# A change to a kernel

A Trainium2 kernel in raw Bass. Each change is traced through the code before it is run; then its result is given, and at the end why.

## The inputs

From the reference program:

~~~python
D_MODEL = 1024
BATCH = 1
SEQ = 512
DEPTH = 1
HEAD_DIM = 64
ATTN_GROUPS = ((128, 1), (512, 4), (2048, 16))
ATTN_HEADS_PER_GROUP = 4
ATTN_HEADS = ATTN_HEADS_PER_GROUP * len(ATTN_GROUPS)
ATTN_WIDTH = ATTN_HEADS * HEAD_DIM
ATTN_OUT_WIDTH = ATTN_HEADS_PER_GROUP * HEAD_DIM
ATTN_BLOCK = 128
ROPE_THETA = 500000.0
ROPE_DIM = HEAD_DIM // 4
RWKV_HEADS = D_MODEL // HEAD_DIM
RWKV_WIDTH = RWKV_HEADS * HEAD_DIM
DECAY_LORA = 64
ICLR_LORA = 64
GATE_LORA = 128
D_FF = 4 * D_MODEL
NORM_EPS = 1e-6
GN_EPS = 64e-5
NEG_INF = -1e30
SPLITS = (ATTN_WIDTH, ATTN_WIDTH, ATTN_WIDTH,
          RWKV_WIDTH, RWKV_WIDTH, RWKV_WIDTH,
          DECAY_LORA, ICLR_LORA, GATE_LORA,
          D_MODEL, D_MODEL)
ATTN_QKV_WIDTH = 3 * ATTN_WIDTH
SHIFT_WIDTH = 3 * RWKV_WIDTH + DECAY_LORA + ICLR_LORA + GATE_LORA
IN_WIDTH = sum(SPLITS)
DEPTH_2 = 2
PLE_DIM = 256
Q_BLOCK = 128
EPS = 1e-6
MLA_HEADS = 8
MLA_Q_RANK = 256
MLA_KV_RANK = 128
MLA_NOPE = 64
MLA_ROPE = 32
def setup_inputs(seed=0):
    out = dict(first_inputs(seed))
    for name, value in second_inputs(seed + 1).items():
        if name != "x":
            out[name + "_2"] = value
    return out
def setup_inputs(seed=0):
    import zlib
    import numpy as np
    out = dict(_drawn_inputs(seed))
    spreads = {}
    factors = {'norm_ffn_pre': 3.283,
     'iclr_a0': 5.085,
     'gn_w': 3.936,
     'gn_b': 5.45,
     'g_q_lora_2': 8.0,
     'g_kv_lora_2': 6.906,
     'g_mla_q_2': 8.0,
     'g_mla_k_2': 8.0,
     'g_diff_q_2': 4.142,
     'g_diff_k_2': 4.327,
     'lam_q1_2': 3.19,
     'lam_q2_2': 8.0,
     'lam_k2_2': 4.911,
     'g_win_q_2': 8.0,
     'g_win_k_2': 8.0,
     'conv_b_2': 4.649,
     'g_ple_in_2': 5.987}
    for name, (base, spread) in spreads.items():
        noise = np.random.default_rng([zlib.crc32(name.encode()), seed]).standard_normal(out[name].shape)
        drawn = base * np.exp(spread * noise) if base else spread * noise
        out[name] = jnp.asarray(drawn.astype(out[name].dtype))
    for name, factor in factors.items():
        out[name] = (out[name] * factor).astype(out[name].dtype)
    return out
~~~

## The kernel

This version passes the check below. Parts that the changes do not touch are left out, as marked.

~~~python
from contextlib import ExitStack
import numpy as np
import concourse.bass as bass
from concourse import mybir
F32 = mybir.dt.float32
F32R = mybir.dt.float32r
I32 = mybir.dt.int32
ALU = mybir.AluOpType
ACT = mybir.ActivationFunctionType
AX = mybir.AxisListType.X
P = 128
T = 512
NQ = T // P
# ... lines 14 to 20 left out
AH, HD = 12, 64
# ... lines 22 to 29 left out
MH, NOPE, ROPE, MV = 8, 64, 32, 64
MQ = NOPE + ROPE
# ... lines 32 to 56 left out
def weight_plan():
# ... lines 58 to 61 left out
    def four(tag, tiles, k=KD, row=0):
# ... lines 63 to 112 left out
    for l in range(LAYERS):
# ... lines 114 to 126 left out
                plan.append(("uk", [tile_of("w_ukv_2", l, 0, (h + i) * P, cols=NOPE, at_col=i * NOPE) for i in range(2)]))
            for h in range(4 * half, 4 * half + 4):
                for t in range(2):
                    plan.append(("uq", [tile_of("w_uq_2", l, t * P, h * MQ, cols=MQ)]))
# ... lines 131 to 147 left out
        for t in range(KD):
            for n in range(4):
                plan.append(("dv", [tile_of("w_in_2", l, t * P, c0 + 1024 + n * P)]))
        gate(1, G_DIFF[0], KD - G_DIFF[0])
        branch(1)
        for n in range(4):
            for t in range(KD):
                plan.append(("sqk", [tile_of("w_in_2", l, t * P, c0 + 1536 + (n + 4 * m) * HD, cols=HD, at_col=m * HD)
# ... lines 156 to 184 left out
    while len(plan) % (RAW * TILES):
        plan.append(("pad", []))
    return plan
def param_columns():
    at, n = {}, 0
    for name, cols in [("c", 8), ("ada_b", 48), ("norm_mix_pre", 8), ("norm_mix_post", 8), ("norm_ffn_pre", 8),
                       ("norm_ffn_post", 8), ("shift_mu", 26), ("decay_w0", 8), ("iclr_a0", 8), ("k_k", 8),
                       ("k_a", 8), ("r_k", 8), ("gn_w", 8), ("gn_b", 8)]:
        at[name] = n
        n += cols
    for name, cols in [("g_mix_2", 8), ("g_q_lora_2", 2), ("g_kv_lora_2", 1), ("g_mla_q_2", 1), ("g_mla_k_2", 1),
# ... lines 196 to 198 left out
        for l in range(LAYERS):
            at[name, l] = n
            n += cols
# ... lines 202 to 252 left out
    for at, d in ((M_MOD4, 4), (M_MOD16, 16)):
# ... lines 254 to 257 left out
class Signals:
    def __init__(self, nc, ctx):
        self.nc, self.ctx, self.of = nc, ctx, {}
    def __getitem__(self, name):
        if name not in self.of:
            self.of[name] = self.ctx.enter_context(self.nc.semaphore(name))
        return self.of[name]
class Counts:
    def __init__(self, eng, sem, step):
        self.eng, self.sem, self.last = eng, sem, step
# ... lines 268 to 272 left out
    def up(self, name):
        self.raised[name] = self.raised.get(name, 0) + 1
        self.last = name
        return 1
    def own(self):
        return self.value(self.last, self.raised[self.last])
    def due(self, name, n=1):
        self.seen[name] = self.seen.get(name, 0) + n
        return self.value(name, self.seen[name])
# ... lines 282 to 296 left out
            for name in now:
                d = now[name] - was.get(name, 0)
                assert d == self.per.get(name, 0), (name, d)
                now[name] += (self.n - 1) * d
def heads_of_first_block(i, h):
    return [(h, max(i - 1, 0), M_NEAR + 256 - (min(i, 1) + 1) * P),
            (GH + h, 0, M_MOD4 + (3 - i) * P),
            (2 * GH + h, 0, M_MOD16 + (3 - i) * P)]
class Buffers:
# ... lines 306 to 312 stand in the diff
        self.x = sb("x", [P, KD, T])
        self.h_hi, self.h_lo = sb("h_hi", [P, KD, T], F32R), sb("h_lo", [P, KD, T], F32R)
        with nc.sbuf_tensor("plain", [P, 2 * KD + 8, T], F32) as plain:
            self.plain = plain
        split = sb("split", [P, 2 * KD + 8, T], F32R)
        self.o_hi, self.o_lo = split[:, 0:KD], split[:, KD:2 * KD]
        self.s_hi, self.s_lo = split[:, 2 * KD:2 * KD + 4], split[:, 2 * KD + 4:]
        self.const = sb("const", [P, C_END])
        self.par = sb("par", [P, ncols])
# ... lines 322 to 327 left out
        self.psum = {"a": ctx.enter_context(nc.psum_tensor("psum_a", [P, BANKS, T], F32)),
                     "d": ctx.enter_context(nc.psum_tensor("psum_d", [P, BANKS, T], F32))}
        c = self.const
        self.ident, self.ones = c[:, C_IDENT:C_IDENT + P], c[:, C_ONES:C_ONES + P]
# ... lines 332 to 370 left out
        self.L_M, self.L_Q, self.L_K = art(0, 8), art(8, 4), art(12, 4)
# ... lines 372 to 377 left out
        self.L_KRQ, self.L_ROWS = self.plain[:, 2 * KD + 3], (art(2, 2), self.L_E6[:, 0:2])
# ... lines 379 to 383 left out
        self.L_HQ, self.L_VT = art(24, 8), ar(30)
# ... lines 385 to 389 left out
    def ar(self, at, n=1, width=None):
        w = width if width is not None else n * T
# ... lines 392 to 394 left out
    def pc(self, name, k=0, l=None):
        at = (self.cols[name] if l is None else self.cols[name, l]) + k
        return self.par[:, at:at + 1]
    def pcs(self, name, n, l=None):
        at = self.cols[name] if l is None else self.cols[name, l]
        return self.par[:, at:at + n]
def gate_bank(b, l, n):
    return b.psum["d"][:, (b.first_gate[l] + n) % BANKS]
# ... lines 403 to 409 left out
        self.ring, self.n, self.ps, self.full, self.free = ring, n, ps, full, free
# ... lines 411 to 413 left out
        self.b, self.plan, self.at, self.old_block = b, plan, 0, False
# ... lines 415 to 417 left out
        self.input = self.output = None
# ... lines 419 to 441 left out
        self.at = t + n
# ... lines 443 to 460 left out
        pe.eng.matmul(dst, wh, lo(t), start=False, stop=False)
        m = pe.eng.matmul(dst, wl, hi(t), start=False, stop=t == k - 1)
    return m
def pe_features(pe, ring, tag, act, k=KD, ready=None):
    tl = pe.tile(ring)
    pe.eng.wait_ge(tl.free, pe.emptied(tl))
    pe_product(pe, tl.ps, tag, *act, k, ready).then_inc(tl.full, pe.up("full_" + ring))
    return tl
def pe_four(pe, ring, tag, act, ready, k=KD, between=None):
    tiles = [pe.tile(ring) for _ in range(4)]
# ... lines 471 to 474 left out
        for tl in tiles:
# ... lines 476 to 488 left out
def pe_tokens(pe, ring, tag, n, act, k=KD, between=None):
    tiles = [pe.tile(ring) for _ in range(NQ)]
    pe.eng.wait_ge(tiles[-1].free, pe.emptied(tiles[-1]))
    for t in range(k):
# ... lines 493 to 497 left out
        for q in range(NQ):
# ... lines 499 to 505 left out
            if t == k - 1:
                m.then_inc(tiles[q].full, pe.up("full_" + ring))
    return tiles[-1]
def pe_plain(pe, ring, lhsT, rhs):
    tl = pe.tile(ring)
# ... lines 511 to 515 left out
    tl = pe.tile("a")
# ... lines 517 to 520 left out
def pe_spread(pe, cols, w, rows, ring="d"):
    tl = pe.tile(ring)
# ... lines 523 to 529 left out
def pe_unused(pe, n):
    n0 = pe.opened["a"]
    pe.eng.wait_ge(pe.sem["free_a"], pe.value("full_a", n0 + 1))
    for _ in range(n):
# ... lines 534 to 543 left out
def pe_norm_direct(pe, N):
    b, tiles = pe.b, [pe.tile("a") for _ in range(NQ)]
    pe.eng.wait_ge(tiles[-1].free, pe.emptied(tiles[-1]))
    after = pe.b.psum["d"][:, pe.opened["d"] % BANKS, 0:2 * P]
    pe.eng.wait_ge(pe.sem["free_d"], pe.value("full_d", pe.opened["d"] + 1))
    for t in range(KD):
        for _ in range(UNUSED[3]):
            pe.eng.matmul(after, b.ident, b.const[:, C_MASK4:C_MASK4 + 2 * P], start=True, stop=True)
        pe.eng.wait_ge(pe.sem["sq_direct"], pe.due("sq_direct"))
        for q, tl in enumerate(tiles):
# ... lines 554 to 559 left out
    tl = pe.tile("d")
    pe.eng.wait_ge(tl.free, pe.emptied(tl))
    for q in range(NQ):
        at = 188 + tiles[q].n % BANKS
# ... lines 564 to 574 left out
    tl = pe.tile("a")
# ... lines 576 to 581 left out
    for _ in range(n):
        pe_features(pe, "a", "gate2", of(pe.b.h_hi, pe.b.h_lo))
def halves_at(p, n_pairs, gates):
    n, at = 2 * gates, p - 1
    return (at + 1) * n // (n_pairs + 1) - at * n // (n_pairs + 1) if 0 <= at <= n_pairs else 0
def pe_gate_halves(pe, n):
    b = pe.b
    for _ in range(n):
        half, at = pe.gate_half, pe.at
        pe.gate_half = 1 - half
        cols = slice(half * T // 2, (half + 1) * T // 2)
        tl = pe.tile("a")
# ... lines 594 to 607 left out
    n_units, turned, tl = len(units), {}, None
# ... lines 609 to 655 left out
    tl = pe.tile("d")
# ... lines 657 to 690 left out
def step_of(n0, m, old, both, new, row, v, out, whole, pt, sink=None):
# ... lines 692 to 774 left out
def of(hi, lo, at=0):
    return (lambda t: hi[:, at + t, :]), (lambda t: lo[:, at + t, :])
# ... lines 777 to 782 left out
    tl = pe.tile("d")
# ... lines 784 to 792 left out
    b, tl = pe.b, pe.tile("d")
# ... lines 794 to 803 left out
def pe_rwkv_keys(pe, j):
    b = pe.b
    tiles = [pe.tile("a") for _ in range(2)]
    pe.eng.wait_ge(tiles[1].free, pe.emptied(tiles[1]))
# ... lines 808 to 810 left out
    for n, (w, x) in enumerate(((wh, b.s_hi), (wh, b.s_lo), (wl, b.s_hi))):
        for tl, r in zip(tiles, ROWS):
# ... lines 813 to 817 left out
class PePieces:
# ... lines 819 to 821 left out
    def part(self, n):
# ... lines 823 to 825 left out
        m = pe_product(pe, self.tile.ps, self.tag, *of(b.h_hi, b.h_lo), KD, None, part=range(self.t, self.t + n))
# ... lines 827 to 838 left out
ROWS = (slice(0, HD), slice(HD, P))
def block(t):
    return lambda v, row, out: t[ROWS[row], 2 * v + out]
def pe_units(pe, ring, *terms, width=HD):
    tiles = [pe.tile(ring) for _ in range(2)]
    pe.eng.wait_ge(tiles[1].free, pe.emptied(tiles[1]))
    for v in range(4):
        for k, (lhsT, rhs) in enumerate(terms):
            for n, (row, out) in enumerate(((0, 0), (1, 1), (0, 1), (1, 0))):
                m = pe.eng.matmul(tiles[row].ps[ROWS[out], v * width:(v + 1) * width], lhsT(v, row, out), rhs(v, row, out),
                                  start=k == 0, stop=k == len(terms) - 1)
                if k == len(terms) - 1 and v == 3 and n >= 2:
                    m.then_inc(tiles[row].full, pe.up("full_" + ring))
    return tiles[1]
def pe_own_rows(pe, ring, lhsT, rhs, chunks):
    tl = pe.tile(ring)
    pe.eng.wait_ge(tl.free, pe.emptied(tl))
    for c in chunks:
        for r in ROWS:
# ... lines 858 to 860 left out
class PeChain:
# ... lines 862 to 864 left out
    def inputs(self):
        pe, b = self.pe, self.b
        for tl in (self.turned, self.inverse, self.values):
            pe.eng.wait_ge(tl.free, pe.taken(tl))
        self.solved = pe_units(pe, "a", (block(b.R_TT), lambda v, row, out: b.R_AM[ROWS[row], 2 * v + out]), width=P)
    def maps(self):
# ... lines 871 to 873 left out
        pe_units(pe, "d", (G, lambda v, row, out: b.R_BL[ROWS[row], 2 * v + out]), width=P)
# ... lines 875 to 878 left out
    def step(self, c):
        pe, b = self.pe, self.b
        pe.eng.wait_ge(self.state.free, pe.taken(self.state))
        tl = self.state = pe.tile("d")
        pe.eng.wait_ge(tl.free, pe.emptied(tl))
        for r in ROWS:
# ... lines 885 to 891 left out
def pe_rwkv(pe, j, chain):
    b = pe.b
    H, AR = of(b.h_hi, b.h_lo), b.R_AR[j % 2]
# ... lines 895 to 897 left out
    pe_features(pe, "a", "g2", of(b.s_hi, b.s_lo, 1), 1)
# ... lines 899 to 905 left out
    pe_features(pe, "d", "branch", of(b.s_hi, b.s_lo, 2), 2)
# ... lines 907 to 938 left out
    for src in (b.R_V, b.R_BH, b.R_KH):
        turned = pe_turned(pe, [src[:, q * P:(q + 1) * P] for q in range(NQ)])
    pe_units(pe, "d", (B, R))
    maps = pe_units(pe, "d", (K, lambda v, row, out: AR[ROWS[row], 2 * v + out]), width=P)
    pe_own_rows(pe, "a", lambda r, c: AR[r, c, 0], lambda r, c: b.ident[r, r], range(8))
    pe.eng.wait_ge(normal.free, pe.taken(normal))
    inverse = pe_turned(pe, [b.R_TN[:, 2 * v:2 * v + 2].rearrange("p u t -> p (u t)") for v in range(4)])
    pe.eng.wait_ge(turned.free, pe.taken(turned))
    pe.eng.wait_ge(maps.free, pe.taken(maps))
    values = pe_units(pe, "a", (block(b.R_KA[:, :, 0]), block(b.R_VN)))
# ... lines 949 to 961 stand in the diff
    m.then_inc(tl.full, pe.up("full_a"))
def pe_head_spread(pe, rows, n, width):
    pe.eng.wait_ge(pe.sem["head_inv"], pe.due("head_inv"))
    tiles = [pe.tile("d") for _ in range(n)]
    pe.eng.wait_ge(tiles[-1].free, pe.emptied(tiles[-1]))
    for g, tl in enumerate(tiles):
        part = slice(32 * g, 32 * g + 32)
        pe.eng.matmul(tl.ps[0:width], pe.b.spread[part, 0:width], rows[part], start=True, stop=True)\
            .then_inc(tl.full, pe.up("full_d"))
def pe_heads(pe, tag, n, v_tag, v_n, spread_at, gates):
    b, H = pe.b, of(pe.b.h_hi, pe.b.h_lo)
    which = b.pair[:, HD - 16:HD + 16]
    for k in range(4):
        q_last = pe_features(pe, "a", tag, H)
    if n == 1:
        k_last = pe_features(pe, "a", tag, H)
    for k in range(n - 1):
        pe_features(pe, "a", tag, H)
    pe_head_sums(pe, q_last, which, [b.L_HQ[:, t] for t in range(4)])
    if n > 1:
        k_last = pe_features(pe, "a", tag, H)
    if v_n == 1:
        v = pe_features(pe, "a", v_tag, H)
        pe_head_spread(pe, b.L_ROWS[1][:, 0], 4, P)
        pe_head_sums(pe, k_last, which, [b.L_HQ[:, 4 + t] for t in range(n)])
        pe_gate(pe, gates)
        pe_head_spread(pe, b.L_ROWS[1][:, 1], n, P)
# ... lines 989 to 994 left out
    pe_head_spread(pe, b.L_ROWS[1][:, 0], 4, P)
    pe_head_sums(pe, k_last, which, [b.L_HQ[:, 4 + t] for t in range(n)])
    v = pe_tokens(pe, "a", v_tag, v_n, H, between={spread_at: lambda: pe_head_spread(pe, b.L_ROWS[1][:, 1], n, P)})
    pe.eng.wait_ge(pe.sem["heads_ready"], pe.due("heads_ready", 2))
    pe.eng.wait_ge(v.free, pe.taken(v))
def pe_mla_inputs(pe):
    b = pe.b
    c = pe_four(pe, "a", "c", of(b.h_hi, b.h_lo), "act_lo")
# ... lines 1003 to 1005 left out
    tl = pe.tile("a")
    pe.eng.wait_ge(tl.free, pe.emptied(tl))
    for g, tiles in enumerate(((0, 1), (2,))):
        for q in range(NQ):
            for i, t in enumerate(tiles):
                m = pe.eng.matmul(tl.ps[:, NQ * g + q:NQ * g + q + 1], b.L_CQ[:, t, q * P:(q + 1) * P], b.ones[:, 0:1],
                                  start=i == 0, stop=i == len(tiles) - 1)
    m.then_inc(tl.full, pe.up("full_a"))
    pe_gate(pe)
    pe.eng.wait_ge(pe.sem["norm_inv"], pe.due("norm_inv"))
    for g in range(2):
        pe_spread(pe, b.col[:, 8 + NQ * g:8 + NQ * (g + 1)], 1, P)
    pe_gate(pe)
    pe.eng.wait_ge(pe.sem["act_lo"], pe.due("act_lo", 3))
def pe_mla_heads(pe, half):
# ... lines 1021 to 1030 stand in the diff
        pe_plain(pe, "d", b.const[0:MQ, C_PERM2:C_PERM2 + MQ], b.L_Q[0:MQ, n])
    turned_queries(0)
    turned_queries(1)
    pe_head_sums(pe, tiles[3], ones, [b.L_HQ[0:MQ, n] for n in range(4)])
    pe_gate_halves(pe, G_MLA[0])
    pe_head_spread(pe, rows[:, 1], 4, MQ)
    turned_queries(2)
    turned_queries(3)
    pe_gate_halves(pe, G_MLA[0])
    pe.eng.wait_ge(pe.sem["query_std"], pe.due("query_std"))
    tl = pe.tile("d")
# ... lines 1042 to 1047 left out
def pe_branch(pe):
    b = pe.b
    for n in range(KD):
        pe_features(pe, "d", "branch2", of(b.o_hi, b.o_lo), BW // P, ready="act_lo" if n == 0 else None)
# ... lines 1052 to 1057 left out
def pe_layer(pe, l):
    b = pe.b
    H = of(b.h_hi, b.h_lo)
# ... lines 1061 to 1065 left out
    for half in range(2):
        pe_mla_heads(pe, half)
        if half == 0:
            pe.eng.wait_ge(pe.sem["lam_parts"], pe.due("lam_parts"))
            pe_plain(pe, "a", b.ones[0:HD], b.col[0:HD, 152:154])
# ... lines 1071 to 1083 left out
    for n in range(4, KD):
        pe_features(pe, "d", "out2", H)
    def ple(n):
        for _ in range(n):
            pe_features(pe, "a", "ple", of(b.s_hi, b.s_lo), 2)
# ... lines 1089 to 1094 left out
    def up(n_hidden):
        for n in range(2 * n_hidden):
            pe_features(pe, "a", "gate_up", H)
    def down(half, n_hidden):
        pe.eng.wait_ge(pe.sem["hid_lo"], pe.due("hid_lo", n_hidden))
        for n in range(KD):
            pe_features(pe, "d", "down2", of(b.o_hi, b.o_lo, G2 * half), n_hidden)
# ... lines 1102 to 1106 left out
    at, opened = pe.at, dict(pe.opened)
# ... lines 1108 to 1112 left out
    last = len(hidden_group(NG2 - 1))
# ... lines 1114 to 1116 left out
    b.first_gate.append(pe.opened["d"])
    pe_four(pe, "d", "pgate", H, "act_lo", between={5: lambda: pe_norm_sums(pe, b.N1), 7: lambda: pe_norm_spread(pe, "a")})
    for n in range(4, KD):
        pe_features(pe, "d", "pgate", H)
def pe_program(eng, sig, b, plan):
    pe = Pe(eng, sig, b, plan)
    H, O = of(b.h_hi, b.h_lo), of(b.o_hi, b.o_lo)
    pe.eng.wait_ge(pe.sem["c_silu"], pe.due("c_silu"))
    tl = pe.tile("d")
# ... lines 1126 to 1139 left out
    for n in range(4, 12):
        raws.append(pe_features(pe, "a", "qk", H))
# ... lines 1142 to 1155 left out
    for n in range(2):
        pe_features(pe, "a", "lora", H)
    pe_features(pe, "a", "rkv", H)
    pe.eng.wait_ge(pe.sem["act_lo"], pe.due("act_lo", 4))
    pe_rwkv_keys(pe, 0)
    pe_features(pe, "a", "rkv", H)
    pe_rwkv_length(pe)
    pe_features(pe, "a", "rkv", H)
# ... lines 1164 to 1166 left out
    pe_features(pe, "a", "gate", H)
    chain.inputs()
    pe_features(pe, "a", "gate", H)
    chain.maps()
    for first in (1, 4):
        tl = pe.tile("a")
# ... lines 1173 to 1179 left out
    tl = pe.tile("a")
# ... lines 1181 to 1186 left out
    for n in range(4, KD):
        pe_features(pe, "d", "branch", O)
# ... lines 1189 to 1193 left out
    def up():
        for n in range(4):
            pe_features(pe, "a", "up1", H)
# ... lines 1197 to 1202 left out
    at, opened = pe.at, dict(pe.opened)
# ... lines 1204 to 1215 left out
class Act(Counts):
    def __init__(self, eng, sem, b):
        super().__init__(eng, sem, "act_step")
# ... lines 1219 to 1223 left out
def act_square(a, N, k, t, src, src_ready=None):
# ... lines 1225 to 1230 left out
    a.eng.activation(N.sq[:, t % 2], src(t), ACT.Square).then_inc(a.sem["sq"], a.up("sq"))
    if t == k - 1:
        a.counts["sq_used"] = base + max(0, k - 2)
def act_squares(a, N, k, src, src_ready=None):
    for t in range(k):
        act_square(a, N, k, t, src, src_ready)
def act_norm_direct(a, N, src, width, dst, bias=None):
    b, base = a.b, a.counts.get("sq_read", 0)
    for t in range(KD):
# ... lines 1240 to 1243 left out
        a.eng.activation(N.sq[:, t % 2], src(t), ACT.Square).then_inc(a.sem["sq_direct"], a.up("sq_direct"))
# ... lines 1245 to 1249 left out
    a.eng.activation(b.col[:, 176:180], b.psum["a"][:, :, 0], ACT.Sqrt, bias=b.eps, scale=1.0 / width)\
        .then_inc(a.sem["act_step"], a.up("act_step"))
    a.eng.wait_ge(a.sem[a.last], a.own())
    a.eng.sem_inc(a.sem["std"], a.up("std"))
    for q in range(NQ):
        a.eng.sem_inc(a.sem["free_a"], a.up("free_a"))
    act_scaled(a, N, range(KD), dst, bias)
def act_root(a, width):
    a.eng.wait_ge(a.sem["full_a"], a.due("full_a"))
    a.eng.activation(a.b.col[:, 176:180], a.bank()[:, 0:NQ], ACT.Sqrt, bias=a.b.eps, scale=1.0 / width)\
        .then_inc(a.sem["free_a"], a.up("free_a"))
    a.eng.wait_ge(a.sem[a.last], a.own())
    a.eng.sem_inc(a.sem["std"], a.up("std"))
def act_norm(a, N, k, src, width, dst=None, bias=None, src_ready=None):
# ... lines 1264 to 1267 left out
def act_scaled(a, N, ts, dst, bias=None):
    for t in ts:
        a.eng.wait_ge(a.sem["scaled"], a.due("scaled"))
        if bias is None:
            a.eng.activation(dst(t), N.tmp[:, t % 4], ACT.Copy).then_inc(a.sem["act_hi"], a.up("act_hi"))
# ... lines 1273 to 1275 left out
def act_rwkv_copy(a, n):
# ... lines 1277 to 1280 left out
    a.eng.activation(a.b.R_U[:, n % 2, 1:], a.bank(), ACT.Copy).then_inc(a.sem["free_a"], a.up("free_a"))
    a.eng.wait_ge(a.sem[a.last], a.own())
    a.eng.sem_inc(a.sem["u_ready"], a.up("u_ready"))
def act_rwkv_keys(a, j):
# ... lines 1285 to 1289 left out
    a.eng.activation(b.R_SW, a.bank(), ACT.Sigmoid, bias=b.pc("decay_w0", j))\
        .then_inc(a.sem["free_a"], a.up("free_a"))
    a.eng.wait_ge(a.sem["full_a"], a.due("full_a"))
    a.eng.wait_ge(a.sem[a.last], a.own())
    a.eng.activation(b.R_AA, a.bank(), ACT.Sigmoid, bias=b.pc("iclr_a0", j)).then_inc(a.sem["free_a"], a.up("free_a"))
    a.eng.wait_ge(a.sem[a.last], a.own())
    a.eng.sem_inc(a.sem["wa_ready"], a.up("wa_ready"))
def act_rwkv_decays(a):
# ... lines 1298 to 1301 left out
    a.eng.activation(b.R_PB[:, :, 1:], chunks(b.R_CUM), ACT.Exp, scale=-DECAY).then_inc(a.sem["act_step"], a.up("act_step"))
    a.eng.wait_ge(a.sem[a.last], a.own())
    a.eng.activation(b.R_CUM, b.R_CUM, ACT.Exp, scale=DECAY).then_inc(a.sem["decays"], a.up("decays"))
def act_rwkv_squares(a, j):
# ... lines 1306 to 1308 left out
    a.eng.activation(b.R_KK, b.R_K, ACT.Square, scale=b.pc("k_k", j)).then_inc(a.sem["kk_sq"], a.up("kk_sq"))
def act_rwkv_length(a):
# ... lines 1311 to 1313 left out
    a.eng.activation(b.R_SW, a.bank(), ACT.Sqrt).then_inc(a.sem["free_a"], a.up("free_a"))
    a.eng.wait_ge(a.sem[a.last], a.own())
    a.eng.sem_inc(a.sem["kk_std"], a.up("kk_std"))
def act_first_gate(a, dst):
    a.eng.wait_ge(a.sem["full_a"], a.due("full_a"))
    a.eng.wait_ge(a.sem[a.last], a.own())
    a.eng.activation(dst, a.bank(), ACT.Sigmoid).then_inc(a.sem["free_a"], a.up("free_a"))
    a.eng.wait_ge(a.sem[a.last], a.own())
    a.eng.sem_inc(a.sem["gate_ready"], a.up("gate_ready"))
def act_rwkv_taken(a, dst, width=T):
    a.eng.wait_ge(a.sem["full_a"], a.due("full_a"))
    a.eng.wait_ge(a.sem[a.last], a.own())
    a.eng.activation(dst, a.bank()[:, 0:width].rearrange("p (u t) -> p u t", t=dst.shape[-1]), ACT.Copy)\
        .then_inc(a.sem["free_a"], a.up("free_a"))
# ... lines 1328 to 1335 left out
def act_rwkv(a, j):
# ... lines 1337 to 1340 left out
    a.eng.activation(b.R_G[j % 3], a.bank(), ACT.Copy).then_inc(a.sem["free_a"], a.up("free_a"))
# ... lines 1342 to 1369 left out
def act_late_gate(a, n):
    a.eng.wait_ge(a.sem["full_a"], a.due("full_a"))
    a.eng.wait_ge(a.sem[a.last], a.own())
    a.eng.activation(a.b.G_SG[n], a.bank(), ACT.Sigmoid).then_inc(a.sem["free_a"], a.up("free_a"))
    a.eng.wait_ge(a.sem[a.last], a.own())
    a.eng.sem_inc(a.sem["late_gate"], a.up("late_gate"))
def act_rwkv_centered(a):
# ... lines 1377 to 1379 left out
    a.eng.activation(b.R_SQ, b.R_YC, ACT.Square).then_inc(a.sem["yc_sq"], a.up("yc_sq"))
def act_rwkv_deviation(a):
# ... lines 1382 to 1384 left out
    a.eng.activation(b.R_STD, a.bank(), ACT.Sqrt, bias=b.gn_eps, scale=1.0 / HD)\
        .then_inc(a.sem["free_a"], a.up("free_a"))
    a.eng.wait_ge(a.sem[a.last], a.own())
    a.eng.sem_inc(a.sem["gn_std"], a.up("gn_std"))
def act_rwkv_high(a, j):
# ... lines 1390 to 1392 left out
    a.eng.activation(b.o_hi[:, j], b.R_O[:, j], ACT.Copy).then_inc(a.sem["act_hi"], a.up("act_hi"))
# ... lines 1394 to 1411 left out
def act_gate(a, n=1):
    b = a.b
    for _ in range(n):
# ... lines 1415 to 1418 left out
        a.eng.activation(b.L_GATE[a.gate], a.bank(), ACT.Copy).then_inc(a.sem["free_a"], a.up("free_a"))
        a.gate += 1
def act_gate_halves(a, n):
    b = a.b
    for _ in range(n):
        cols = slice(a.gate_half * T // 2, (a.gate_half + 1) * T // 2)
        a.eng.wait_ge(a.sem["full_a"], a.due("full_a"))
        a.eng.wait_ge(a.sem[a.last], a.own())
        a.eng.activation(b.L_GATE[a.gate][:, cols], a.bank()[:, cols], ACT.Copy).then_inc(a.sem["free_a"], a.up("free_a"))
# ... lines 1428 to 1435 left out
def act_rows(a, steps, high, gates=None, hold=False):
    b, pairs = a.b, [st.rows[2 * q:2 * q + 2] for st in steps for q in range(2)]
    for p in range(len(pairs) + 4):
        if 0 <= p - 1 < len(pairs):
            for u in pairs[p - 1]:
                a.eng.wait_ge(a.sem["s_ready"], a.due("s_ready"))
                a.eng.wait_ge(a.sem[a.last], a.own())
                a.eng.activation(u.x, u.x, ACT.Exp, bias=u.neg, scale=1.0 if u.scale is None else u.scale, accum_out=u.sum)\
                    .then_inc(a.sem["e_done"], a.up("e_done"))
            st = steps[(p - 1) // 2]
            if st.sink is not None and p % 2 == 0:
# ... lines 1447 to 1449 left out
        if 0 <= p - 2 < len(pairs):
            for u in pairs[p - 2]:
                for k, dst in u.pt:
                    a.eng.wait_ge(a.sem["full_a"], a.due("full_a"))
                    a.eng.wait_ge(a.sem[a.last], a.own())
                    a.eng.activation(dst, a.bank()[:, 0:dst.shape[1] * P].rearrange("p (k t) -> p k t", t=P), ACT.Copy)\
                        .then_inc(a.sem["free_a"], a.up("free_a"))
        if gates:
            gates(p)
        for f in range(len(steps) // 2):
# ... lines 1460 to 1464 left out
            a.eng.activation(high(f), steps[2 * f].whole, ACT.Copy).then_inc(a.sem["act_hi"], a.up("act_hi"))
def act_attention(a, units, lag=2, gates=0):
    n_units = len(units)
    for s in range(n_units + lag + 1):
        if 0 <= s - 1 < n_units:
            u = units[s - 1]
            a.eng.wait_ge(a.sem["s_ready"], a.due("s_ready"))
            if u.sink is not None:
                a.eng.wait_ge(a.sem[a.last], a.own())
                a.eng.activation(u.sunk, u.sink, ACT.Exp, bias=u.neg).then_inc(a.sem["act_step"], a.up("act_step"))
            a.eng.wait_ge(a.sem[a.last], a.own())
            a.eng.activation(u.e, u.s, ACT.Exp, bias=u.neg, scale=1.0 if u.scale is None else u.scale, accum_out=u.sum)\
                .then_inc(a.sem["e_done"], a.up("e_done"))
        act_gate_halves(a, s % 2 * halves_at(s // 2, n_units // 2, gates))
        if 0 <= s - lag < n_units and units[s - lag].v:
            u = units[s - lag]
            for b0 in range(0, len(u.v), 4):
# ... lines 1482 to 1484 left out
                a.eng.activation(u.pt[:, b0 * P:b0 * P + w], a.bank()[:, 0:w], ACT.Copy)\
                    .then_inc(a.sem["free_a"], a.up("free_a"))
# ... lines 1487 to 1491 left out
def act_output_square(a, u):
    a.eng.wait_ge(a.sem["o_written"], a.due("o_written"))
    a.eng.wait_ge(a.sem[a.last], a.own())
    a.eng.activation(u.square[0], u.o, ACT.Square, accum_out=u.square[1]).then_inc(a.sem["act_step"], a.up("act_step"))
def act_head_root(a, dst, rows, width, name):
    a.eng.wait_ge(a.sem["full_a"], a.due("full_a"))
    a.eng.wait_ge(a.sem[a.last], a.own())
    a.eng.activation(dst[0:rows], a.bank()[0:rows], ACT.Sqrt, bias=a.b.eps[0:rows], scale=1.0 / width)\
        .then_inc(a.sem["free_a"], a.up("free_a"))
    a.eng.wait_ge(a.sem[a.last], a.own())
    a.eng.sem_inc(a.sem[name], a.up(name))
def act_heads(a, n, v_width, gates):
    b = a.b
    for t in range(4):
        act_twice(a, b.L_Q[:, t], b.L_HQ[:, t], P)
    if n == 1:
        act_twice(a, b.L_K[:, 0], b.L_HQ[:, 4], P)
    for t in range(n - 1):
        act_twice(a, b.L_K[:, t], b.L_HQ[:, 4 + t], P)
    act_head_root(a, b.L_ROWS[1][:, 0], P, HD, "head_std")
    if n > 1:
        act_twice(a, b.L_K[:, n - 1], b.L_HQ[:, 3 + n], P)
    if v_width == P:
        a.eng.wait_ge(a.sem["full_a"], a.due("full_a"))
        a.eng.wait_ge(a.sem[a.last], a.own())
        a.eng.activation(b.L_VT, a.bank(), ACT.Copy).then_inc(a.sem["free_a"], a.up("free_a"))
        act_head_root(a, b.L_ROWS[1][:, 1], 32 * n, HD, "head_std")
# ... lines 1519 to 1521 left out
        a.eng.activation(b.L_V[:, :, 0:P], a.bank().rearrange("p (q n) -> p q n", q=NQ), ACT.Copy)\
            .then_inc(a.sem["free_a"], a.up("free_a"))
        return
    act_gate(a, gates)
    act_head_root(a, b.L_ROWS[1][:, 1], 32 * n, HD, "head_std")
    for q in range(NQ):
        a.eng.wait_ge(a.sem["full_a"], a.due("full_a"))
        a.eng.wait_ge(a.sem[a.last], a.own())
        a.eng.activation(b.L_V[:, q, 0:v_width], a.bank()[:, 0:v_width], ACT.Copy)\
            .then_inc(a.sem["free_a"], a.up("free_a"))
def act_twice(a, dst, sq, rows, gain=None):
    a.eng.wait_ge(a.sem["full_a"], a.due("full_a"))
    ps = a.bank()
    a.eng.wait_ge(a.sem[a.last], a.own())
    a.eng.activation(dst[0:rows], ps[0:rows], ACT.Identity, scale=1.0 if gain is None else gain[0:rows])\
        .then_inc(a.sem["act_step"], a.up("act_step"))
    a.eng.wait_ge(a.sem[a.last], a.own())
    a.eng.activation(sq[0:rows], ps[0:rows], ACT.Square).then_inc(a.sem["free_a"], a.up("free_a"))
def act_mla_inputs(a, l):
# ... lines 1541 to 1543 left out
    act_twice(a, b.L_KR, b.L_KRQ, P, b.pc("g_mla_k_2", 0, l))
    act_gate(a)
    a.eng.wait_ge(a.sem["full_a"], a.due("full_a"))
    ps = a.bank()
    for g, width in enumerate((QR, KVR)):
        name = "free_a" if g else "act_step"
# ... lines 1550 to 1553 left out
    a.eng.sem_inc(a.sem["std"], a.up("std"))
    act_gate(a)
    for n in range(3):
        a.eng.wait_ge(a.sem["scaled"], a.due("scaled"))
        a.eng.activation(b.s_hi[:, n], b.L_CN[:, n], ACT.Copy).then_inc(a.sem["act_hi"], a.up("act_hi"))
    act_gate(a)
def act_mla_heads(a, l, half):
    b = a.b
    if half == 0:
        a.eng.wait_ge(a.sem["lam_parts"], a.due("lam_parts"))
    for n in range(2):
        a.eng.wait_ge(a.sem["full_a"], a.due("full_a"))
        ps = a.bank()
# ... lines 1567 to 1578 stand in the diff
        a.eng.activation(b.L_V[:, q, half * 256:half * 256 + 256], a.bank()[:, 0:256], ACT.Copy)\
            .then_inc(a.sem["free_a"], a.up("free_a"))
    if half == 0:
        a.eng.wait_ge(a.sem["key_roped"], a.due("key_roped"))
    for n in range(4):
        name = "keys_joined" if n == 3 else "act_step"
        a.eng.wait_ge(a.sem[a.last], a.own())
        a.eng.activation(b.L_K[NOPE:MQ, n], b.L_KR[NOPE:MQ], ACT.Copy).then_inc(a.sem[name], a.up(name))
    act_head_root(a, b.L_ROWS[0][:, 0], P, MQ, "query_std")
    act_gate_halves(a, 2 * G_MLA[0])
def act_turned(a, gain=None):
    b = a.b
    for f in range(4):
        a.eng.wait_ge(a.sem["full_a"], a.due("full_a"))
        a.eng.activation(b.L_E[:, f], a.bank(), ACT.Identity, scale=1.0 if gain is None else gain)\
            .then_inc(a.sem["free_a"], a.up("free_a"))
        a.eng.wait_ge(a.sem[a.last], a.own())
        a.eng.sem_inc(a.sem["o_plain"], a.up("o_plain"))
        a.eng.wait_ge(a.sem[a.last], a.own())
        a.eng.activation(b.o_hi[:, f], b.L_E[:, f], ACT.Copy).then_inc(a.sem["act_hi"], a.up("act_hi"))
# ... lines 1599 to 1603 left out
def act_wide(a, dst):
    a.eng.wait_ge(a.sem["full_a"], a.due("full_a"))
    a.eng.wait_ge(a.sem[a.last], a.own())
    a.eng.activation(dst, a.bank(), ACT.Copy).then_inc(a.sem["free_a"], a.up("free_a"))
    a.eng.wait_ge(a.sem[a.last], a.own())
    a.eng.sem_inc(a.sem["inv_wide"], a.up("inv_wide"))
# ... lines 1610 to 1622 left out
def act_layer(a, l, ins):
    b, N = a.b, a.b.N1
    h, _ = of(b.h_hi, b.h_lo)
# ... lines 1626 to 1632 left out
    for half in range(2):
        act_mla_heads(a, l, half)
        if half == 0:
            a.eng.wait_ge(a.sem["full_a"], a.due("full_a"))
            a.eng.wait_ge(a.sem[a.last], a.own())
            a.eng.activation(b.col[:, 154:156], a.bank()[:, 0:2], ACT.Exp).then_inc(a.sem["free_a"], a.up("free_a"))
            a.eng.wait_ge(a.sem[a.last], a.own())
            a.eng.sem_inc(a.sem["lam_exp"], a.up("lam_exp"))
# ... lines 1641 to 1647 left out
    a.eng.activation(b.col[:, 100:116], b.col[:, 100:116], ACT.Sqrt, bias=b.eps, scale=1.0 / DV)\
        .then_inc(a.sem["act_step"], a.up("act_step"))
    a.eng.wait_ge(a.sem[a.last], a.own())
    a.eng.sem_inc(a.sem["out_std"], a.up("out_std"))
# ... lines 1652 to 1659 left out
    for n in range(KD):
        a.eng.wait_ge(a.sem["merged"], a.value("merged", a.counts["merged"] - KD + n + 1))
        a.eng.wait_ge(a.sem[a.last], a.own())
        a.eng.activation(b.h_hi[:, n], b.L_M[:, n], ACT.Copy).then_inc(a.sem["act_hi"], a.up("act_hi"))
    if 16 * (l + 1) > 0:
        a.eng.wait_ge(a.sem["pe_loaded"], a.value("pe_loaded", 16 * (l + 1)))
    for t in range(2):
        a.eng.wait_ge(a.sem[a.last], a.own())
        a.eng.activation(b.s_hi[:, t], b.L_PE[:, t], ACT.Copy).then_inc(a.sem["act_hi"], a.up("act_hi"))
    def ple(n0, n):
        for k in range(n0, n0 + n):
            a.eng.wait_ge(a.sem["full_a"], a.due("full_a"))
            a.eng.wait_ge(a.sem[a.last], a.own())
            a.eng.activation(b.Y8[:, k], a.bank(), ACT.Copy).then_inc(a.sem["free_a"], a.up("free_a"))
# ... lines 1674 to 1683 left out
    for n in range(FF2 // P):
        a.eng.wait_ge(a.sem["full_a"], a.due("full_a"))
        a.eng.wait_ge(a.sem[a.last], a.own())
        a.eng.activation(b.F_G[:, n % 2, 1:T + 1], a.bank(), ACT.Copy).then_inc(a.sem["free_a"], a.up("free_a"))
        a.eng.wait_ge(a.sem["full_a"], a.due("full_a"))
        a.eng.wait_ge(a.sem[a.last], a.own())
        a.eng.activation(b.F_U[:, n % 2], a.bank(), ACT.Copy).then_inc(a.sem["free_a"], a.up("free_a"))
        a.eng.wait_ge(a.sem[a.last], a.own())
        a.eng.sem_inc(a.sem["gu_ready"], a.up("gu_ready"))
        a.eng.wait_ge(a.sem["conv"], a.due("conv"))
        a.eng.wait_ge(a.sem[a.last], a.own())
        a.eng.activation(b.F_A, b.F_C, ACT.Gelu_apprx_tanh, bias=b.pc("conv_b_2", n, l))\
# ... lines 1696 to 1698 left out
        a.eng.activation(b.o_hi[:, n % (2 * G2)], b.F_F, ACT.Copy).then_inc(a.sem["act_hi"], a.up("act_hi"))
# ... lines 1700 to 1705 left out
def act_program(eng, sig, b, ins):
    a = Act(eng, sig, b)
    eng.sem_inc(sig["free_a"], BANKS)
    a.raised["free_a"] = BANKS
    eng.dma_start(b.par[:, :], ins["params"]).then_inc(sig["par_loaded"], 16)
    eng.dma_start(b.const[:, :], ins["const"]).then_inc(sig["const_loaded"], 16)
    for dst, src in ((b.posrow_i, ins["pos_rows"]), (b.posi[:, :], ins["pos_cols"])):
        eng.dma_start(dst, src).then_inc(sig["loaded"], 16)
    a.eng.wait_ge(a.sem["par_loaded"], a.due("par_loaded", 16))
    a.eng.activation(b.col[:, 0:8], b.pcs("c", KD), ACT.Sigmoid).then_inc(a.sem["sigmoid_c"], a.up("sigmoid_c"))
    h, hl = of(b.h_hi, b.h_lo)
# ... lines 1717 to 1725 left out
    for n in range(12):
        a.eng.wait_ge(a.sem["full_a"], a.due("full_a"))
        a.eng.wait_ge(a.sem[a.last], a.own())
        a.eng.activation((b.A_Q if n < 6 else b.A_K)[:, n % 6], a.bank(), ACT.Copy, scale=HD ** -0.5 if n < 6 else 1.0)\
            .then_inc(a.sem["free_a"], a.up("free_a"))
    for w0, w in ((0, 512), (512, 256)):
        for q in range(NQ):
            a.eng.wait_ge(a.sem["full_a"], a.due("full_a"))
            a.eng.wait_ge(a.sem[a.last], a.own())
            a.eng.activation(b.A_V[:, q, w0:w0 + w], a.bank()[:, 0:w], ACT.Copy)\
                .then_inc(a.sem["free_a"], a.up("free_a"))
    act_rows(a, row_columns(steps_1(b), b), lambda f: b.s_hi[:, 2 + f], hold=True)
    for n in range(2):
# ... lines 1739 to 1742 left out
        a.eng.activation(b.R_U[:, n, 1:], a.bank(), ACT.Copy).then_inc(a.sem["free_a"], a.up("free_a"))
        a.eng.wait_ge(a.sem[a.last], a.own())
        a.eng.sem_inc(a.sem["u_ready"], a.up("u_ready"))
# ... lines 1746 to 1748 left out
    a.eng.activation(b.R_K[0:LORA], b.R_K[0:LORA], ACT.Tanh).then_inc(a.sem["act_step"], a.up("act_step"))
    a.eng.wait_ge(a.sem[a.last], a.own())
    a.eng.sem_inc(a.sem["lora_act"], a.up("lora_act"))
    a.eng.wait_ge(a.sem[a.last], a.own())
    a.eng.activation(b.s_hi[:, 0], b.R_K, ACT.Copy).then_inc(a.sem["act_hi"], a.up("act_hi"))
# ... lines 1754 to 1756 left out
    a.eng.activation(b.R_V, b.R_V, ACT.Sigmoid).then_inc(a.sem["act_step"], a.up("act_step"))
    a.eng.wait_ge(a.sem[a.last], a.own())
    a.eng.sem_inc(a.sem["lora_act"], a.up("lora_act"))
    a.eng.wait_ge(a.sem[a.last], a.own())
    a.eng.activation(b.s_hi[:, 1], b.R_V, ACT.Copy).then_inc(a.sem["act_hi"], a.up("act_hi"))
# ... lines 1762 to 1770 left out
    for n in range(KD):
        a.eng.wait_ge(a.sem["merged"], a.due("merged"))
        a.eng.wait_ge(a.sem[a.last], a.own())
        a.eng.activation(b.h_hi[:, n], b.G_M[:, n], ACT.Copy).then_inc(a.sem["act_hi"], a.up("act_hi"))
# ... lines 1775 to 1778 left out
    for n in range(FF1 // P):
# ... lines 1780 to 1783 left out
        a.eng.activation(b.F_R[:, n % 4], a.bank(), ACT.Relu).then_inc(a.sem["free_a"], a.up("free_a"))
        a.eng.wait_ge(a.sem[a.last], a.own())
        a.eng.activation(b.o_hi[:, n % 8], b.F_R[:, n % 4], ACT.Square).then_inc(a.sem["hid_hi"], a.up("hid_hi"))
# ... lines 1787 to 1847 left out
def dve_spread_used(v):
    v.eng.wait_ge(v.sem[v.last], v.own())
    v.eng.sem_inc(v.sem["free_d"], v.up("free_d"))
def dve_norm_split(v, N, k, src, gain, hi, lo, bias=None, between=None, summed=False):
# ... lines 1852 to 1872 left out
def dve_norm_add(v, N, gain, last=None):
# ... lines 1874 to 1910 left out
def dve_ada(v, first, last):
# ... lines 1912 to 1918 left out
    if last:
        v.eng.wait_ge(v.sem[v.last], v.own())
        v.eng.sem_inc(v.sem["ada_rows"], v.up("ada_rows"))
# ... lines 1922 to 1990 left out
    both = v.each(b.const[:, C_MASK4 + 2 * P:C_MASK4 + 3 * P], 4)
# ... lines 1992 to 2006 left out
        ps = v.units(P)
# ... lines 2008 to 2090 left out
def dve_rwkv_centered(v):
# ... lines 2092 to 2097 left out
    v.eng.sem_inc(v.sem["centered"], v.up("centered"))
# ... lines 2099 to 2119 left out
def dve_rows(v, steps, high, low, extra=None, hold=False):
    b, pairs, base = v.b, [st.rows[2 * q:2 * q + 2] for st in steps for q in range(2)], v.counts.get("e_done", 0)
    for p in range(len(pairs) + 5):
        if p < len(pairs):
            parts = [u.masks or [b.zero.to_broadcast([P, T]) if u.dist is None else u.dist] for u in pairs[p]]
            at, least = [0, 0], [FLOOR if u.least is None else u.least for u in pairs[p]]
            for k in range(len(parts[0])):
                for i, u in enumerate(pairs[p]):
# ... lines 2128 to 2136 left out
                    if u.scale is None or u.dist is not None:
                        v.eng.tensor_scalar(u.neg, u.top, -1.0 if u.scale is None else -u.scale, None, ALU.mult)\
# ... lines 2139 to 2143 left out
            if st.sink is not None and p % 2:
# ... lines 2145 to 2150 left out
        if p % 2 and p >= 3 and p // 2 - 1 < len(steps):
            st = steps[p // 2 - 1]
            v.eng.wait_ge(v.sem["e_done"], v.value("e_done", base + 2 * (p - 1)))
            if st.sink is not None:
# ... lines 2155 to 2159 left out
        if p % 2 == 0 and 0 <= p // 2 - 2 < len(steps):
# ... lines 2161 to 2167 left out
            if p % 4 == 2:
                v.eng.wait_ge(v.sem[v.last], v.own())
                v.eng.sem_inc(v.sem["o_turned"], v.up("o_turned"))
# ... lines 2171 to 2178 left out
def dve_attention(v, us, lag=2, extra=None, late=None):
    b, eng = v.b, v.eng
    base = v.counts.get("e_done", 0)
    late_by = 1 if us[0].ready == "p_ready" else 0
    for s in range(len(us) + lag + 1 + late_by):
        if s < len(us):
# ... lines 2185 to 2188 left out
            if u.dist is not None:
# ... lines 2190 to 2192 left out
            at, least = 0, FLOOR if u.least is None else u.least
            for m in parts:
                w = m.shape[1]
# ... lines 2196 to 2214 left out
        if 0 <= s - lag - 1 - late_by < len(us) and us[s - lag - 1 - late_by].v:
            u = us[s - lag - 1 - late_by]
            if u.ready == "p_ready":
# ... lines 2218 to 2222 left out
                v.eng.sem_inc(v.sem["o_written"], v.up("o_written"))
            else:
                if u.sink is not None:
# ... lines 2226 to 2245 left out
def dve_head_inverse(v, rows):
    v.eng.wait_ge(v.sem["head_std"], v.due("head_std"))
    v.eng.wait_ge(v.sem[v.last], v.own())
    v.eng.reciprocal(rows, rows).then_inc(v.sem["head_inv"], v.up("head_inv"))
def dve_heads(v, heads, n):
    b = v.b
    for part, at, rows in ((heads[0:4], 0, P), (heads[4:], 1, 32 * n)):
        dve_head_inverse(v, b.L_ROWS[1][0:rows, at])
# ... lines 2254 to 2259 left out
        v.eng.sem_inc(v.sem["heads_ready"], v.up("heads_ready"))
# ... lines 2261 to 2268 left out
def dve_mla_inputs(v, l):
    b = v.b
    v.eng.wait_ge(v.sem["full_d"], v.due("full_d"))
    dve_rope(v, b.L_KR, v.bank(), slice(NOPE, MQ), b.L_CN[:, 0])
    v.eng.wait_ge(v.sem[v.last], v.own())
    v.eng.sem_inc(v.sem["key_roped"], v.up("key_roped"))
# ... lines 2275 to 2277 left out
    for n in range(4):
        if n in (0, 2):
            v.eng.wait_ge(v.sem["full_d"], v.due("full_d"))
        if n < 3:
# ... lines 2282 to 2285 left out
            v.eng.wait_ge(v.sem[v.last], v.own())
            v.eng.scalar_tensor_tensor(b.L_CN[:, n], b.L_C[:, n], gain, inv, ALU.mult, ALU.mult)\
                .then_inc(v.sem[name], v.up(name))
            v.eng.wait_ge(v.sem[v.last], v.own())
            v.eng.sem_inc(v.sem["scaled"], v.up("scaled"))
        if n:
            v.eng.wait_ge(v.sem["act_hi"], v.due("act_hi"))
            v.eng.wait_ge(v.sem[v.last], v.own())
            v.eng.tensor_tensor(b.s_lo[:, n - 1], b.L_CN[:, n - 1], b.s_hi[:, n - 1].bitcast(F32), ALU.subtract)\
# ... lines 2295 to 2304 stand in the diff
            v.eng.wait_ge(v.sem["keys_joined"], v.due("keys_joined"))
            for k in range(4):
                v.eng.wait_ge(v.sem["full_d"], v.due("full_d"))
                v.eng.wait_ge(v.sem[v.last], v.own())
                v.eng.scalar_tensor_tensor(b.L_K[0:MQ, k], b.L_K[0:MQ, k], b.col[0:MQ, 137:138], v.bank()[0:MQ], ALU.mult, ALU.mult)\
                    .then_inc(v.sem["free_d"], v.up("free_d"))
        v.eng.wait_ge(v.sem["full_d"], v.due("full_d"))
        dve_rope(v, b.L_Q[:, n], v.bank(), slice(0, MQ), b.L_M[:, 0])
    v.eng.wait_ge(v.sem["full_d"], v.due("full_d"))
# ... lines 2314 to 2317 left out
    v.eng.sem_inc(v.sem["heads_ready"], v.up("heads_ready"))
# ... lines 2319 to 2324 left out
def dve_branch(v, first, last=False):
    b = v.b
    for n in range(KD):
        v.eng.wait_ge(v.sem["gate_ready"], v.due("gate_ready"))
        sg = b.L_GATE[n]
        if first:
# ... lines 2331 to 2334 left out
            v.eng.sem_inc(v.sem["merged"], v.up("merged"))
# ... lines 2336 to 2346 left out
def dve_splits(v, n, lo, src, hi):
    for f in range(n):
# ... lines 2349 to 2351 left out
        v.eng.tensor_tensor(lo[:, f], src(f), hi[:, f].bitcast(F32), ALU.subtract)\
# ... lines 2353 to 2388 left out
def dve_layer(v, l):
    b, N = v.b, v.b.N1
    h, hl = of(b.h_hi, b.h_lo)
    o = of(b.o_hi, b.o_lo)
# ... lines 2393 to 2395 left out
    for k, (name, scale) in enumerate((("g_mla_q_2", MQ ** -0.5), ("g_diff_q_2", HD ** -0.5),
# ... lines 2397 to 2403 left out
    v.eng.tensor_copy(b.col[0:NOPE, 137:138], b.pc("g_mla_k_2", 0, l)[0:NOPE]).then_inc(v.sem["dve_step"], v.up("dve_step"))
    for k, at in ((1, 96), (2, 116)):
# ... lines 2406 to 2432 left out
    v.eng.sem_inc(v.sem["o_done"], v.up("o_done"))
# ... lines 2434 to 2440 left out
    dve_branch(v, False, last=True)
    for t in range(2):
        v.eng.wait_ge(v.sem["act_hi"], v.due("act_hi"))
        v.eng.wait_ge(v.sem[v.last], v.own())
        v.eng.tensor_tensor(b.s_lo[:, t], b.L_PE[:, t], b.s_hi[:, t].bitcast(F32), ALU.subtract)\
            .then_inc(v.sem["act_lo"], v.up("act_lo"))
    for n in range(KD):
# ... lines 2448 to 2451 left out
        v.eng.sem_inc(v.sem["x_ready"], v.up("x_ready"))
# ... lines 2453 to 2478 left out
        at = n % (2 * G2)
# ... lines 2480 to 2482 left out
    for grp in range(groups + 1):
# ... lines 2484 to 2496 left out
        if grp:
            for n in range(KD):
# ... lines 2499 to 2501 left out
                if grp == groups:
                    v.eng.wait_ge(v.sem[v.last], v.own())
                    v.eng.sem_inc(v.sem["x_ready"], v.up("x_ready"))
# ... lines 2505 to 2515 left out
    for n in range(KD):
# ... lines 2517 to 2525 left out
        v.eng.sem_inc(v.sem["x_final" if l == LAYERS - 1 else "x_ready"], v.up("x_final" if l == LAYERS - 1 else "x_ready"))
# ... lines 2527 to 2532 left out
def dve_program(eng, sig, b):
    v = Dve(eng, sig, b)
    eng.sem_inc(sig["free_d"], BANKS)
# ... lines 2536 to 2599 left out
    for n, src in enumerate((b.R_K, b.R_V)):
# ... lines 2601 to 2636 left out
    for n in range(KD):
# ... lines 2638 to 2641 left out
        v.eng.sem_inc(v.sem["y_ready"], v.up("y_ready"))
# ... lines 2643 to 2658 left out
    def downs(g):
        for n in range(KD):
# ... lines 2661 to 2669 left out
            if g == FF1 // P // 4 - 1:
                v.eng.wait_ge(v.sem[v.last], v.own())
                v.eng.sem_inc(v.sem["y_ready"], v.up("y_ready"))
# ... lines 2673 to 2687 left out
def build(nc, ins, out, plan):
    blocks = len(plan) // TILES
    cols, ncols = param_columns()
    with ExitStack() as ctx:
# ... lines 2692 to 2700 left out
        def _(eng):
# ... lines 2702 to 2731 left out
        def _(eng):
# ... lines 2733 to 2754 left out
        def _(eng):
            pe_program(eng, sig, b, plan)
        @block.scalar
        def _(eng):
            act_program(eng, sig, b, ins)
        @block.vector
        def _(eng):
# ... lines 2762 to 2764 left out
    for t, (_, pieces) in enumerate(plan):
        for name, layer, row, rows, col, cols, at_row, at_col in pieces:
# ... lines 2767 to 2772 left out
def pack_params(inputs):
    cols, n = param_columns()
# ... lines 2775 to 2783 left out
    for key, at in cols.items():
# ... lines 2785 to 2817 left out
~~~

## The check

Each version is built for the chip and then run in the instruction-level simulator with its race detector on. The run must end, and the outputs must be finite and agree with the reference within bounds. A version can fail by a data race, a semaphore race, a deadlock, NaN or inf, wrong values, a read of memory that it has not written, or a refusal by the build. The simulator fills memory that was never written with NaN and refuses most reads of bytes that still belong to an earlier tile.

## Change 1, to the kernel above

~~~diff
--- before.py
+++ after.py
@@ -306,7 +306,7 @@
     def __init__(self, nc, ctx, ncols, cols):
         def sb(name, shape, dt=F32):
             return ctx.enter_context(nc.sbuf_tensor(name, shape, dt))
-        self.cols, self.first_gate = cols, []
+        self.cols, self.first_gate, self.key_banks = cols, [], []
         self.raw = sb("raw", [P, RAW, TILES * P])
         self.w_hi = sb("w_hi", [P, SPLIT, TILES * P], F32R)
         self.w_lo = sb("w_lo", [P, SPLIT, TILES * P], F32R)
@@ -949,13 +949,14 @@
     if chain:
         pe_rwkv_variance(pe)
     return PeChain(pe, maps, inverse, values)
-def pe_head_sums(pe, last, which, srcs, shared=None):
+def pe_head_sums(pe, last, which, srcs, shared=None, own=None):
     if last:
         pe.eng.wait_ge(last.free, pe.taken(last))
     tl = pe.tile("a")
     pe.eng.wait_ge(tl.free, pe.emptied(tl))
     for g, src in enumerate(srcs):
-        m = pe.eng.matmul(tl.ps[32 * g:32 * g + 32], which[0:src.shape[0]], src, start=True, stop=shared is None)
+        m = pe.eng.matmul(tl.ps[32 * g:32 * g + 32], own[g] if own else which[0:src.shape[0]], src, start=True,
+                          stop=shared is None)
     if shared is not None:
         for g in range(len(srcs)):
             m = pe.eng.matmul(tl.ps[32 * g:32 * g + 32], which, shared, start=False, stop=True)
@@ -1021,10 +1022,12 @@
     b = pe.b
     ones, rows = b.ones[0:MQ, 0:32], b.L_ROWS[0]
     for n in range(2):
-        pe_features(pe, "a", "uk", of(b.s_hi, b.s_lo, 2), 1)
-    tiles = [pe_features(pe, "a", "uq", of(b.s_hi, b.s_lo), 2) for _ in range(4)]
-    pe.eng.wait_ge(pe.sem["key_sq"], pe.due("key_sq", 4))
-    pe_head_sums(pe, None, ones, [b.L_HQ[0:NOPE, 4 + n] for n in range(4)], b.L_KRQ[0:MQ])
+        b.key_banks.append(pe_features(pe, "a", "uk", of(b.s_hi, b.s_lo, 2), 1).ps)
+    tiles = [pe_features(pe, "a", "uq", of(b.s_hi, b.s_lo), 2)]
+    pe.eng.wait_ge(pe.sem["key_sq"], pe.due("key_sq", 2))
+    pe_head_sums(pe, None, ones, [b.L_HQ[r, 4 + n] for n in range(2) for r in ROWS], b.L_KRQ[0:MQ],
+                 [b.ones[r, 0:32] for n in range(2) for r in ROWS])
+    tiles += [pe_features(pe, "a", "uq", of(b.s_hi, b.s_lo), 2) for _ in range(3)]
     v = pe_tokens(pe, "a", "uv", 2, of(b.s_hi, b.s_lo, 2), 1)
     def turned_queries(n):
         pe.eng.wait_ge(tiles[n].free, pe.taken(tiles[n]))
@@ -1567,12 +1570,14 @@
         a.eng.wait_ge(a.sem[a.last], a.own())
         a.eng.activation(b.L_K[0:NOPE, 2 * n], ps[0:NOPE], ACT.Copy).then_inc(a.sem["key_raw"], a.up("key_raw"))
         a.eng.wait_ge(a.sem[a.last], a.own())
-        a.eng.activation(b.L_K[0:NOPE, 2 * n + 1], ps[NOPE:2 * NOPE], ACT.Copy).then_inc(a.sem["free_a"], a.up("free_a"))
-        a.eng.wait_ge(a.sem[a.last], a.own())
-        a.eng.sem_inc(a.sem["key_raw"], a.up("key_raw"))
+        a.eng.activation(b.L_K[0:NOPE, 2 * n + 1], ps[NOPE:2 * NOPE], ACT.Copy).then_inc(a.sem["act_step"], a.up("act_step"))
+        a.eng.wait_ge(a.sem["key_sq"], a.due("key_sq"))
+        a.eng.wait_ge(a.sem[a.last], a.own())
+        a.eng.sem_inc(a.sem["free_a"], a.up("free_a"))
     for n in range(4):
         act_twice(a, b.L_Q[:, n], b.L_HQ[:, n], MQ, b.col[:, 140:141])
-    act_head_root(a, b.L_ROWS[0][:, 1], P, MQ, "head_std")
+        if n == 0:
+            act_head_root(a, b.L_ROWS[0][:, 1], P, MQ, "head_std")
     for q in range(NQ):
         a.eng.wait_ge(a.sem["full_a"], a.due("full_a"))
         a.eng.wait_ge(a.sem[a.last], a.own())
@@ -2295,10 +2300,11 @@
                 .then_inc(v.sem["act_lo"], v.up("act_lo"))
 def dve_mla_heads(v):
     b = v.b
-    for n in range(4):
+    for n in range(2):
+        ps = b.key_banks.pop(0)
         v.eng.wait_ge(v.sem["key_raw"], v.due("key_raw"))
         v.eng.wait_ge(v.sem[v.last], v.own())
-        v.eng.tensor_tensor(b.L_HQ[0:NOPE, 4 + n], b.L_K[0:NOPE, n], b.L_K[0:NOPE, n], ALU.mult).then_inc(v.sem["key_sq"], v.up("key_sq"))
+        v.eng.tensor_tensor(b.L_HQ[:, 4 + n], ps, ps, ALU.mult).then_inc(v.sem["key_sq"], v.up("key_sq"))
     dve_head_inverse(v, b.L_ROWS[0][:, 1])
     for n in range(4):
         if n == 2:
~~~

### Trace

1. The hunks in order.
   - `Buffers.__init__` gains the build-time list `key_banks`.
   - `pe_head_sums` gains `own`, a stationary operand per group.
   - `pe_mla_heads` records the PSUM views of the two `uk` tiles, issues one `uq` tile, waits for two `key_sq`, issues the key sums from full 128-row slots of `L_HQ`, then issues three more `uq` tiles.
   - `act_mla_heads` raises `key_raw` once per tile, makes the second copy an `act_step`, and waits for `key_sq` before raising `free_a`. The key `act_head_root` moves to just after query 0.
   - `dve_mla_heads` squares `ps` from PSUM into `L_HQ[:, 4 + n]`, two trips instead of four.

2. Do the names exist when used? `pe_program` is traced before the Vector block in `build`. Per half it appends two `.ps` views, and `dve_mla_heads` pops two with `pop(0)`. The lists match in first-in order. `ps` is one bank, [128, 512], and `L_HQ[:, 4 + n]` is a [128, 512] slot. That closes.

3. Semaphore counts for one half. `key_raw`: ACT raises it on the copies into `L_K[0:NOPE, 0]` and `L_K[0:NOPE, 2]`, two in all. VectorE waits for one per trip, two in all. `key_sq`: VectorE raises it twice, PE waits with `due("key_sq", 2)`, and ACT waits once in each of its two trips. `free_a` is raised once per `uk` tile, by `sem_inc` after the own-engine wait and after `key_sq`. The totals agree.

4. Tile order on ring "a". PE: uk0, uk1, uq0, key sums, uq1, uq2, uq3, then uv. ACT: two key trips, `act_twice` for n = 0, `act_head_root`, `act_twice` for n = 1, 2, 3, then V. The order agrees, so each `a.bank()` is the tile that PE filled.

5. Can it hang? PE needs uk0 and uk1 before VectorE can square, and both are issued before PE waits for `key_sq`. ACT in trip 0 waits for `key_sq` 1, which needs only `key_raw` 1, already raised by ACT itself. Trip 1 repeats with 2. The key sums need a fourth bank, freed by an older tile. There is no cycle in the printed lines.

6. The key sums. Groups g = 0..3 take (n, r) = (0, 0:64), (0, 64:128), (1, 0:64), (1, 64:128), which are heads 0, 1, 2, 3, because tile n holds head 2n in its low half. `own[g]` is `b.ones[r, 0:32]` on the same rows as its source, so the operand partitions agree. Each group starts its own quadrant, `tl.ps[32 * g:32 * g + 32]`, and the `L_KRQ[0:MQ]` matmuls add there with `start=False`. The has_written bits are per quadrant, so one group's start does not clear another's. Groups on row tiles 0 and 64 write one bank, but in different quadrants.

7. Write-after-read on `L_HQ` slots 4 and 5 in the second half. ACT waited in the first half for the key sums' `full_a` before `act_head_root`, and raises `key_raw` for the next half only later. VectorE's overwrite therefore follows the PE reads. Head 1's and head 3's copies in `L_K` are used by VectorE only after `keys_joined`, which ACT raises after its own-step waits.

8. Which engines read the `uk` bank, and when? Take n = 0, values relative to this half. ACT runs `a.eng.activation(b.L_K[0:NOPE, 2 * n], ps[0:NOPE], ACT.Copy).then_inc(a.sem["key_raw"], ...)`, so `key_raw` becomes 1. ACT then waits only for that same value and starts the copy from `ps[NOPE:2 * NOPE]`, 64 partitions, 512 columns. VectorE is released by the same increment and starts `tensor_tensor(b.L_HQ[:, 4 + n], ps, ps, ALU.mult)`, which reads partitions 0 to 127 of that bank. Partitions 64 to 127, quadrants 2 and 3, are read by both.

9. Does anything order those two reads? ACT's wait for `key_sq` stands after the second copy, so it guards only the `free_a` increment. VectorE has no wait for that `act_step`. The old code raised a second `key_raw` after the second copy and squared `L_K` in SBUF; the SBUF read is gone, and with it the separation of ring "a" banks from VectorE here. Trip n = 1 has the same shape. The Trainium skill's PSUM page says that ScalarE and VectorE reads of one bank and quadrant at the same time raise PSUM_COLLISION, reads against reads included, and mostly return wrong data. The chip does not arbitrate. The two reads are unordered and are released by the same event.

10. Is the new VectorE operand pair legal? Both inputs of `tensor_tensor` are PSUM tensors. The same page allows at most one: with two, the second reads as zeros and no error is reported. Squares would then be zero, the key sums would hold only the `L_KRQ` part, and the key norm would be finite but too small. This occurs on every schedule where that rule is modelled. The skill names no build refusal for it, though one is conceivable.

11. Write-before-read of the square itself: PE filled the bank before ACT's `full_a` wait, and ACT's completed copy raised `key_raw`, so VectorE sees finished matmul data. No unwritten read arises.

12. Weighing. Two faults sit on one instruction: the unordered ACT and VectorE reads of quadrants 2 and 3 of a `uk` bank, and the two PSUM inputs. The operand fault is schedule-independent, but shows only as wrong values in the final comparison, or as a refusal that no stated rule promises. The bank conflict is met as soon as the first trip runs, since one increment releases both readers. The forecast is a PSUM bank conflict, reported as a race, with wrong values from the second PSUM operand next, and a refusal by the build behind that.

Verdict before the run: it fails with a data race (chance of passing: 21 in 100).

### Result

The version was refused by the build.

~~~text
AssertionError: tensor_tensor: in0 and in1 cannot both be in PSUM; an instruction reads at most one non-scalar input from PSUM (copy one to SBUF first)
  line 2768, in _: dve_program(eng, sig, b)
  line 2692, in dve_program: dve_layer(v, l)
  line 2421, in dve_layer: dve_mla_heads(v)
  line 2307, in dve_mla_heads: v.eng.tensor_tensor(b.L_HQ[:, 4 + n], ps, ps, ALU.mult).then_inc(v.sem["key_sq"], v.up("key_sq"))
~~~

## Trying a fix

Step 10 found this fault: the refused line 2307 in `dve_mla_heads` passes `ps` as both in0 and in1, both in PSUM. A repair can put one factor in SBUF. Steps 8 and 9 add a second need: the ACT and VectorE reads of quadrants 2 and 3 of the bank must be ordered, here by letting `key_raw` follow both ACT reads.

~~~diff
--- before.py
+++ after.py
@@ -1569,7 +1569,7 @@
         ps = a.bank()
         a.eng.wait_ge(a.sem[a.last], a.own())
-        a.eng.activation(b.L_K[0:NOPE, 2 * n], ps[0:NOPE], ACT.Copy).then_inc(a.sem["key_raw"], a.up("key_raw"))
-        a.eng.wait_ge(a.sem[a.last], a.own())
-        a.eng.activation(b.L_K[0:NOPE, 2 * n + 1], ps[NOPE:2 * NOPE], ACT.Copy).then_inc(a.sem["act_step"], a.up("act_step"))
+        a.eng.activation(b.L_K[0:NOPE, 2 * n], ps[0:NOPE], ACT.Copy).then_inc(a.sem["act_step"], a.up("act_step"))
+        a.eng.wait_ge(a.sem[a.last], a.own())
+        a.eng.activation(b.L_K[0:NOPE, 2 * n + 1], ps[NOPE:2 * NOPE], ACT.Copy).then_inc(a.sem["key_raw"], a.up("key_raw"))
         a.eng.wait_ge(a.sem["key_sq"], a.due("key_sq"))
         a.eng.wait_ge(a.sem[a.last], a.own())
@@ -2305,5 +2305,7 @@
         v.eng.wait_ge(v.sem["key_raw"], v.due("key_raw"))
         v.eng.wait_ge(v.sem[v.last], v.own())
-        v.eng.tensor_tensor(b.L_HQ[:, 4 + n], ps, ps, ALU.mult).then_inc(v.sem["key_sq"], v.up("key_sq"))
+        v.eng.tensor_copy(b.L_HQ[:, 4 + n], ps).then_inc(v.sem["dve_step"], v.up("dve_step"))
+        v.eng.wait_ge(v.sem[v.last], v.own())
+        v.eng.tensor_tensor(b.L_HQ[:, 4 + n], b.L_HQ[:, 4 + n], ps, ALU.mult).then_inc(v.sem["key_sq"], v.up("key_sq"))
     dve_head_inverse(v, b.L_ROWS[0][:, 1])
     for n in range(4):
~~~

The multiply now has one SBUF and one PSUM input, and waits for its own copy. `key_raw` still rises once per trip, now after both ACT reads; `key_sq` still rises once, after VectorE's last read, before `free_a`. No cycle arises. The remaining risk is in left-out lines: rows 64 to 127 of `L_HQ` slots 4 and 5, and the key root written earlier into `L_ROWS[0]`, may meet another use of that space. Passing is likelier. Chance of passing: 77 in 100.

The patched version passed the check.

The run confirms that the build accepts the patched version and that its results pass; it was not run on a chip. The patch cures the fault and keeps the 128-row squares and the early key sums. It costs one extra VectorE copy per trip and gives up the overlap of VectorE's read with ScalarE's second copy. The `key_raw` move was not tested alone. ScalarE could instead form the square with `ACT.Square`, as `act_twice` does.

## Why change 1 failed

An instruction may take at most one non-scalar input from PSUM; the message states the rule, and the Trainium skill's PSUM page gives the same limit for VectorE. The same view passed twice counts as two inputs. Before the change the line multiplied `b.L_K[0:NOPE, n]` by itself. Those were two SBUF reads of slots into which ScalarE had copied the keys, so the limit did not apply.

On a chip. The build refuses this version, so no program exists and nothing reaches a chip.

The trace in hindsight. Step 10 found the cause, and step 12 ranked it wrongly. Step 10 took the page's account of silent zeros as the outcome and called a refusal merely "conceivable"; step 12 placed it last. The check's own list includes a refusal by the build, and this fault, visible in the operands of one instruction, was refused while that instruction was being traced, before any run. The bank conflict could therefore not be met first.

The conflict of steps 8 and 9 is a second fault by the code, but no run shows it: the first version never ran, and the patched version raises `key_raw` only on ScalarE's second copy. Its pass does not tell whether the check would have reported the conflict.

To carry over. When a VectorE two-input operation is moved from SBUF copies to a PSUM bank, count its PSUM tensor inputs, the same view twice being two, and rank a breach of that limit as a build refusal before any race.
